# A change to a kernel

A Trainium2 kernel in Tile. Each change is traced through the code before it is run; then its result is given, and at the end why.

## The inputs

From the reference program:

~~~python
D_MODEL = 1024
BATCH = 1
SEQ = 512
DEPTH = 2
N_META = 16
BLOCK = 128
PAD = BLOCK - N_META
SSM_GROUPS = 16
SSM_GROUP_CH = 16
SSM_WIDTH = SSM_GROUPS * SSM_GROUP_CH
SSM_STATE = 64
SWA_HEADS = 8
SWA_KV_HEADS = 2
HEAD_DIM = 64
WINDOW = 128
SWA_WIDTH = SWA_HEADS * HEAD_DIM
SWA_KV_WIDTH = SWA_KV_HEADS * HEAD_DIM
MLA_HEADS = 4
MLA_Q_RANK = 192
MLA_KV_RANK = 128
MLA_NOPE = 64
MLA_ROPE = 32
MLA_V = 64
MLA_WIDTH = MLA_HEADS * MLA_V
ROPE_THETA = 10000.0
MIX_WIDTH = SSM_WIDTH + SWA_WIDTH + MLA_WIDTH
IN_WIDTH = SSM_WIDTH + SWA_WIDTH + 2 * SWA_KV_WIDTH + MLA_Q_RANK + MLA_KV_RANK + MLA_ROPE
IN_SPLITS = (SSM_WIDTH,
             SSM_WIDTH + SWA_WIDTH,
             SSM_WIDTH + SWA_WIDTH + SWA_KV_WIDTH,
             SSM_WIDTH + SWA_WIDTH + 2 * SWA_KV_WIDTH,
             SSM_WIDTH + SWA_WIDTH + 2 * SWA_KV_WIDTH + MLA_Q_RANK,
             SSM_WIDTH + SWA_WIDTH + 2 * SWA_KV_WIDTH + MLA_Q_RANK + MLA_KV_RANK)
D_FF = 4 * D_MODEL
EPS = 1e-6
~~~

The reference program's inputs, by name, type and shape:

~~~text
x: float32 [1, 512, 1024]
meta_tokens: float32 [16, 1024]
norm_pre_mix: float32 [2, 1024]
norm_post_mix: float32 [2, 1024]
norm_pre_mlp: float32 [2, 1024]
norm_post_mlp: float32 [2, 1024]
w_in: float32 [2, 1024, 1376]
w_out: float32 [2, 1024, 1024]
norm_heads: float32 [2, 1024]
ssm_a_re: float32 [2, 16, 64]
ssm_a_im: float32 [2, 16, 64]
ssm_log_step: float32 [2, 16]
ssm_b_re: float32 [2, 16, 64, 16]
ssm_b_im: float32 [2, 16, 64, 16]
ssm_c_re: float32 [2, 16, 16, 64]
ssm_c_im: float32 [2, 16, 16, 64]
ssm_d: float32 [2, 256]
ssm_w_glu: float32 [2, 256, 256]
ssm_b_glu: float32 [2, 256]
swa_sinks: float32 [2, 8]
mla_q_norm: float32 [2, 192]
mla_kv_norm: float32 [2, 128]
mla_w_uq: float32 [2, 192, 384]
mla_w_uk: float32 [2, 128, 256]
mla_w_uv: float32 [2, 128, 256]
w_mlp_up: float32 [2, 1024, 4096]
w_mlp_down: float32 [2, 4096, 1024]
~~~

## The kernel

This version passes the check below. Parts that the changes do not touch are left out, as marked.

~~~python
import math
from contextlib import ExitStack
import numpy as np
import concourse.bass as bass
import concourse.bacc as bacc
import concourse.tile as tile
from concourse import mybir
from concourse._compat import with_exitstack
from concourse.bass_utils import run_bass_kernel_spmd
F32 = mybir.dt.float32
F32R = mybir.dt.float32r
BF16 = mybir.dt.bfloat16
I32 = mybir.dt.int32
AF = mybir.ActivationFunctionType
ALU = mybir.AluOpType
PSUM = bass.MemoryType.PSUM
P = 128
D = 1024
KD = 8
DEPTH = 2
NM = 16
T = 528
H0 = (0, 272)
HN = (272, 256)
NB_IN, NB_OUT, NCH = 11, 8, 4
NB = NB_IN + NB_OUT + 2 * 8 * NCH
FULL_IN = ()
FULL_OUT = ()
FULL_C0 = ()
RS = ((2.4, 1.5), (0.75, 2.2))
RA = ((2.76, 2.5), (0.92, 3.5))
CU = 6
WB = (11, 0)
NF = 9
FL = (4, 4)
HP = 100
HW = 50
TLS = False
CD = (3, 5)
CA = (0, 0)
CZ = (1, 3)
CL = 4
TAB = 72
SLOT = 4352
KVW = 4448
EPS = 1e-6
NEG = -1e30
MAGIC = float(1.5 * 2 ** 23)
MAGIC13 = float(1.5 * 2 ** 10)
TWO_PI = 6.283185
GC = 0.7978845608028654
CLAMP = 44.0
SMALL = {}
# ... lines 54 to 58 left out
NSMALL = _o
@with_exitstack
def hybrid(ctx, tc, xT, wblk, small, wglu, wuq, wukv, bD, cD, ident_d, bias_d, tbias_d, mask_d, rope_d, tau_d, outT):
    nc = tc.nc
    V, S, PE = nc.vector, nc.scalar, nc.tensor
    cp = ctx.enter_context(tc.tile_pool(name="cp", bufs=1))
    slot = ctx.enter_context(tc.tile_pool(name="slot", bufs=4))
    mem = ctx.enter_context(tc.tile_pool(name="mem", bufs=1))
    wraw = ctx.enter_context(tc.tile_pool(name="wraw", bufs=4))
    wsp = ctx.enter_context(tc.tile_pool(name="wsp", bufs=3))
    wk = ctx.enter_context(tc.tile_pool(name="wk", bufs=1))
    nt = ctx.enter_context(tc.tile_pool(name="nt", bufs=1))
    tiny = ctx.enter_context(tc.tile_pool(name="tiny", bufs=4))
    psd = ctx.enter_context(tc.tile_pool(name="psd", bufs=2, space=PSUM))
    psm = ctx.enter_context(tc.tile_pool(name="psm", bufs=1, space=PSUM))
    uid = [0]
    def mk(pool, shape, dt, tag, **kw):
        uid[0] += 1
        return pool.tile(shape, dt, tag=tag, name=f"{tag}_{uid[0]}", **kw)
    def mk_slot(dt):
        return mk(slot, [P, SLOT], dt, "slot")
    def mk_hl():
        return mk_slot(F32R)[:, :4352].rearrange("p (x k t) -> p x k t", x=2, k=KD)
    def f32(ap):
        return ap.bitcast(F32)
    def const(src, shape, dt, nm):
        t = cp.tile(shape, dt, tag=nm, name=nm)
        nc.gpsimd.dma_start(out=t, in_=src)
        return t
    h = [cp.tile([P, KD, HN[i]], F32, tag=f"h{i}", name=f"h{i}") for i in range(2)]
# ... lines 89 to 94 left out
    ones = cp.tile([P, 1], F32, tag="ones", name="ones")
    V.memset(ones, 1.0)
    epst = cp.tile([P, 1], F32, tag="epst", name="epst")
# ... lines 98 to 102 left out
    def sm(l, nm, j=None):
        o, w = SMALL[nm]
        return small_sb[l][:, o:o + w] if j is None else small_sb[l][:, o + j:o + j + 1]
    def act(out, in_, func=AF.Copy, **kw):
        S.activation(out, in_, func, **kw)
    def load_half(l, b, q):
        raw = mk(wraw, [P, 4 * P], F32, "raw")
        nc.sync.dma_start(out=raw, in_=wblk[l * NB + b, q])
        w = mk(wsp, [P, 2, 4, P], F32R, "w")
        hi = w[:, 0].rearrange("p k m -> p (k m)")
        with tc.high_priority(offset=HW):
            act(hi, raw)
            V.tensor_tensor(w[:, 1].rearrange("p k m -> p (k m)"), raw, f32(hi), op=ALU.subtract)
        return w
    flip = [0]
    def gemm(l, b, srcs):
        if len(srcs) == 2:
            flip[0] ^= 1
        if len(srcs) == 2 and flip[0]:
            pair = mk(psm, [P, 2, 512], F32, "bu")
            pss = [pair[:, 0], pair[:, 1]]
        else:
            pss = [mk(psd, [P, 512], F32, "d") for _ in srcs]
        exact = srcs[0][0].dtype == F32
        for q in range(2):
            if exact:
                raw = mk(wraw, [P, 4 * P], F32, "raw")
                nc.sync.dma_start(out=raw, in_=wblk[l * NB + b, q])
                for (a, n), ps in zip(srcs, pss):
                    for k in range(4):
                        PE.matmul(ps[:, :n], lhsT=raw[:, k * P:(k + 1) * P], rhs=a[:, 4 * q + k, :n],
                                  start=q + k == 0, stop=q + k == 4)
                continue
            w = load_half(l, b, q)
            for (a, n), ps in zip(srcs, pss):
                i = 12 * q
                for wi, ai in ((0, 0), (0, 1), (1, 0)):
                    for k in range(4):
                        PE.matmul(ps[:, :n], lhsT=w[:, wi, k, :], rhs=a[:, ai, 4 * q + k, :n], start=i == 0, stop=i == 23)
                        i += 1
        return pss
    def split(hi, lo, src, gain=None):
        if gain is None:
            act(hi, src)
            V.tensor_tensor(lo, src, f32(hi), op=ALU.subtract)
        else:
            act(hi, src, scale=gain)
            V.scalar_tensor_tensor(lo, src, gain, f32(hi), op0=ALU.mult, op1=ALU.subtract)
    def rows(*tiles):
        return [t[:, i] for t in tiles for i in range(t.shape[1])]
    def chain_tmp():
        return rows(mk(nt, [P, 3, 272], F32, "ch"))
    def tmp_p():
        return mk(wk, [P, 2, 272], F32, "wP", bufs=3)
    def tmp_q():
        return mk(wk, [P, 2, 272], F32, "wQ", bufs=2)
    def mix_tmp(s5):
        if s5:
            return rows(tmp_p(), tmp_q())
        return rows(mk(wk, [P, 3, 272], F32, "am"))
    def sumsq(tm, src, nk, n):
        acc = tm[0][:, :n]
        for k in range(nk):
            if k == 0:
                act(acc, src(k), AF.Square)
            else:
                sq = tm[1 + k % 2][:, :n]
                act(sq, src(k), AF.Square)
                V.tensor_tensor(acc, acc, sq, op=ALU.add)
        return acc
    def colsum(acc, n, tag, second=None):
        ps = mk(psd if tag == "d" else psm, [P, 512], F32, tag)
        PE.matmul(ps[:, :n], lhsT=ones[:, 0:1].to_broadcast([P, P]), rhs=acc, start=True, stop=second is None)
        if second is not None:
            PE.matmul(ps[:, :n], lhsT=ones[:96, 0:1].to_broadcast([96, P]), rhs=second, start=False, stop=True)
        return ps[:, :n]
    def rsqrt(tm, x, n, dim, out=None):
        r, t = tm[1][:, :n], tm[2][:, :n]
        act(r, x, AF.Ln, scale=1.0 / dim, bias=epst[:, 0:1])
        act(r, r, AF.Exp, scale=-0.5)
        act(t, r, AF.Square)
        V.scalar_tensor_tensor(t, x, dim * EPS, t, op0=ALU.add, op1=ALU.mult)
        V.tensor_scalar(t, t, -0.5 / dim, 1.5, op0=ALU.mult, op1=ALU.add)
        V.tensor_tensor(r if out is None else out, r, t, op=ALU.mult)
        return r
    def recip(tm, c, x, n, dim):
        t = tm[2][:, :n]
        act(c, x, AF.Ln, scale=1.0 / dim, bias=epst[:, 0:1])
        act(c, c, AF.Exp, scale=-1.0)
        V.scalar_tensor_tensor(t, x, dim * EPS, c, op0=ALU.add, op1=ALU.mult)
        V.tensor_scalar(t, t, -1.0 / dim, 2.0, op0=ALU.mult, op1=ALU.add)
        V.tensor_tensor(c, c, t, op=ALU.mult)
    def exp_acc(out, x, scratch):
        n, nf = scratch
        V.tensor_scalar(x, x, -85.0, 85.0, op0=ALU.max, op1=ALU.min)
        V.tensor_scalar(n, x, 1.4426950408889634, MAGIC, op0=ALU.mult, op1=ALU.add)
        V.tensor_scalar(n, n, MAGIC, None, op0=ALU.subtract)
        V.scalar_tensor_tensor(out, n, -0.693359375, x, op0=ALU.mult, op1=ALU.add)
        V.scalar_tensor_tensor(out, n, 2.12194440e-4, out, op0=ALU.mult, op1=ALU.add)
        V.tensor_scalar(nf, out, 1.0 / 5040, 1.0 / 720, op0=ALU.mult, op1=ALU.add)
        for c in (1.0 / 120, 1.0 / 24, 1.0 / 6, 0.5, 1.0, 1.0):
            V.tensor_tensor(nf, nf, out, op=ALU.mult)
            V.tensor_scalar(nf, nf, c, None, op0=ALU.add)
        ni = mk(tiny, [P, 8], I32, "ni", bufs=1)
        V.tensor_scalar(ni, n, 127.0, float(2 ** 23), op0=ALU.add, op1=ALU.mult)
        V.tensor_tensor(out, nf, ni.bitcast(F32), op=ALU.mult)
    def s5_prep(L):
        l = L["l"]
        t8 = lambda nm: mk(tiny, [P, 8], F32, nm, bufs=1)
        a, b, s1, s2 = t8("pa"), t8("pb"), t8("ps1"), t8("ps2")
        step, r, phi, plo = t8("pstep"), t8("pr"), t8("phi"), t8("plo")
        V.tensor_copy(a, sm(l, "lstep"))
        exp_acc(step, a, (s1, s2))
        V.tensor_tensor(a, sm(l, "are"), step, op=ALU.mult)
        exp_acc(r, a, (s1, s2))
        V.tensor_tensor(a, sm(l, "aim"), step, op=ALU.mult)
        V.tensor_scalar(a, a, 1.0 / (2 * math.pi), None, op0=ALU.mult)
        V.tensor_scalar(b, a, MAGIC, None, op0=ALU.add)
        V.tensor_scalar(b, b, MAGIC, None, op0=ALU.subtract)
        V.tensor_tensor(a, a, b, op=ALU.subtract)
        V.tensor_scalar(b, a, MAGIC13, None, op0=ALU.add)
        V.tensor_scalar(phi, b, MAGIC13, None, op0=ALU.subtract)
        V.tensor_tensor(plo, a, phi, op=ALU.subtract)
        tab = mk(mem, [P, 2, 8, TAB], F32, "tab")
        tau = tmp_p()[:, 0, :TAB]
        if l == 0:
            with tc.high_priority():
                nc.sync.dma_start(out=tau, in_=tau_d)
        else:
            nc.gpsimd.dma_start(out=tau, in_=tau_d)
        taub = tau.unsqueeze(1).to_broadcast([P, 4, TAB])
        for i0 in range(0, 8, 4):
# ... lines 235 to 238 left out
            V.scalar_tensor_tensor(x, km, MAGIC, x, op0=ALU.subtract, op1=ALU.subtract)
            V.tensor_tensor(km, taub, plo[:, i0:i0 + 4].unsqueeze(2).to_broadcast([P, 4, TAB]), op=ALU.mult)
            V.tensor_tensor(x, km, x, op=ALU.subtract)
            V.tensor_scalar(km, x, MAGIC, None, op0=ALU.add)
            V.scalar_tensor_tensor(x, km, MAGIC, x, op0=ALU.subtract, op1=ALU.subtract)
        act(tab[:, 0], tab[:, 1], AF.Sin, scale=TWO_PI / 2)
        last = S.activation(tab[:, 1], tab[:, 1], AF.Sin, scale=-TWO_PI)
        pre = tc.keep_in_program_order(S.preload_act_table_set("natural_log_exp_and_others"))
        ctx.enter_context(tc.issue_after(pre.ins))
        x = tab[:, 0]
        act(x, x, AF.Square)
        V.tensor_scalar(x, x, -2.0, 1.0, op0=ALU.mult, op1=ALU.add)
        ar, ai = sm(l, "are"), sm(l, "aim")
        nr, den, cr, ci, r4 = t8("nr"), t8("den"), t8("cr"), t8("ci"), t8("pr4")
# ... lines 253 to 255 left out
        V.tensor_scalar(nr, lr, 1.0, None, op0=ALU.subtract)
        V.tensor_tensor(li, r, tab[:, 1, :, 0], op=ALU.mult)
        V.tensor_tensor(r4, r, r, op=ALU.mult)
        V.tensor_tensor(r4, r4, r4, op=ALU.mult)
        V.tensor_tensor(a, ar, ar, op=ALU.mult)
        V.tensor_tensor(b, ai, ai, op=ALU.mult)
        V.tensor_tensor(a, a, b, op=ALU.add)
        V.reciprocal(den, a)
        V.tensor_tensor(a, nr, ar, op=ALU.mult)
        V.tensor_tensor(b, li, ai, op=ALU.mult)
        V.tensor_tensor(cr, a, b, op=ALU.add)
        V.tensor_tensor(cr, cr, den, op=ALU.mult)
        V.tensor_tensor(a, li, ar, op=ALU.mult)
        V.tensor_tensor(b, nr, ai, op=ALU.mult)
        V.tensor_tensor(ci, a, b, op=ALU.subtract)
        V.tensor_tensor(ci, ci, den, op=ALU.mult)
        def flat(t, n):
            return t.rearrange("p a t -> p (a t)")[:, :n]
        def cmul(dst, src, fr, fi, iq):
            ni = iq.stop - iq.start
            pq = flat(tmp_q(), 128 * ni)
            p4, q4 = (pq[:, 64 * ni * e:64 * ni * e + 64 * ni].rearrange("p (c i j) -> p c i j", c=2, i=ni) for e in range(2))
            frb = fr[:, iq].unsqueeze(2).to_broadcast([P, ni, 32])
            fib = fi[:, iq].unsqueeze(2).to_broadcast([P, ni, 32])
            for c in range(2):
                V.tensor_tensor(p4[:, c], src[c], frb, op=ALU.mult)
                V.tensor_tensor(q4[:, c], src[c], fib, op=ALU.mult)
            V.tensor_tensor(dst[0], p4[:, 0], q4[:, 1], op=ALU.subtract)
            V.tensor_tensor(dst[1], p4[:, 1], q4[:, 0], op=ALU.add)
        vt = mk(mem, [P, CL, 2, 8, 32], F32, "vt")
        wt = mk(mem, [P, 2, 8, P], F32, "wt")
        tt = mk(mem, [P, 8, CL, 32], F32, "tt")
        rs = mk(mem, [P, 8 * 68], F32, "rs")
        braw = flat(tmp_p(), 512).rearrange("p (c i j) -> p c i j", c=2, i=8)
        nc.gpsimd.dma_start(out=braw, in_=bD[l])
        nc.gpsimd.dma_start(out=vt[:, CL - 1], in_=cD[l])
        nc.gpsimd.memset(tt, 0.0)
        nci = chain_tmp()[0][:, :256].rearrange("p (i j) -> p i j", i=8)
        V.tensor_scalar(nci, vt[:, CL - 1, 1], -1.0, None, op0=ALU.mult)
        t3 = mk(psm, [P, 512], F32, "y")
        for i0 in range(0, 8, 4):
            iq = slice(i0, i0 + 4)
            ws = [flat(tmp_p(), 512).rearrange("p (i s j) -> p i s j", i=4, s=CL) for _ in range(2)]
            at = lambda m: [w[:, :, CL - 1 - m, :] for w in ws]
            cmul(at(0), [braw[:, c, iq] for c in range(2)], cr, ci, iq)
            for m in range(1, CL):
                cmul(at(m), at(m - 1), lr, li, slice(i0, i0 + 4))
            for c in range(2):
                ps = mk(psm, [P, 512], F32, "pt")
                for j in range(4):
                    PE.transpose(ps[:, j * P:(j + 1) * P], ws[c][:, j].rearrange("p a b -> p (a b)"), ident)
                act(wt[:, c, iq, :], ps.rearrange("p (j m) -> p j m", j=4))
            for j in range(4):
                i = i0 + j
                for c, rhs in enumerate((vt[:, CL - 1, 0, i, :], nci[:, i, :])):
                    PE.matmul(t3[:, 32 * i:32 * i + 32], lhsT=ws[c][:, j].rearrange("p a b -> p (a b)"), rhs=rhs,
                              start=c == 0, stop=c == 1)
        t3v = t3[:, :256].rearrange("p (i j) -> p i j", i=8)
        act(tt[:, :, 3, :], t3v)
        for so in range(3):
            for q in range(so + 1):
                f = 32 * (q + 3 - so)
                act(tt[32 * q:32 * q + 32, :, so, :], t3v[f:f + 32])
        for m in range(CL):
            for i0 in range(0, 8, 4):
                iq = slice(i0, i0 + 4)
                cmul([vt[:, m, c, iq] for c in range(2)], [vt[:, (m - 1) % CL, c, iq] for c in range(2)], lr, li, iq)
        L["s5"] = dict(r4=r4, rs=rs, tab=tab, wt=wt, vt=vt, tt=tt)
    def norm_in(l, hf, n, tag):
        with tc.high_priority(offset=HP):
            return norm_in_(l, hf, n, tag)
    def norm_in_(l, hf, n, tag):
        a, _ = gains(l, hf, 0, n, "g_in", (l, hf) in FULL_IN)
        tm = chain_tmp()
        acc = sumsq(tm, lambda k: h[hf][:, k, :n], KD, n)
        r = mk(nt, [P, 272], F32, "rc", bufs=2)
        rsqrt(tm, colsum(acc, n, tag), n, D, r[:, :n])
        return a, r
    def gains(l, hf, o, n, gn, full):
        if full:
            two = mk_slot(F32)
            a, a2 = (two[:, 2176 * i:2176 * i + 2176].rearrange("p (k t) -> p k t", k=KD) for i in range(2))
        else:
            a = mk_hl()
        for k in range(KD):
            if full:
                act(a[:, k, :n], h[hf][:, k, o:o + n], scale=sm(l, gn, k))
            else:
                split(a[:, 0, k, :n], a[:, 1, k, :n], h[hf][:, k, o:o + n], sm(l, gn, k))
        return (a, a2) if full else (a, None)
    def new_layer(l):
        L = dict(l=l)
        kv_ = mk(mem, [P, KVW], F32, "kv")
        L["kh"] = kv_[:96, :4 * T].rearrange("p (d t) -> p d t", d=4)
        L["k2"] = kv_[:, 4 * T:6 * T].rearrange("p (d t) -> p d t", d=2)
        L["vm"] = kv_[:, 6 * T:6 * T + 1280].rearrange("p (t c) -> p t c", t=5)
        L["vs"] = mk(mem, [P, 5, P], F32, "vs")
        for kv in range(2):
            o = 64 * (1 - kv)
            nc.gpsimd.memset(L["k2"][o:o + 64, kv, :], 0.0)
        nc.gpsimd.memset(L["vm"][:, 0], 0.0)
        nc.gpsimd.memset(L["vs"][:, 0], 0.0)
        return L
    def w_in(L, hf, ar, M):
        l, n, t0 = L["l"], HN[hf], H0[hf]
        a, r = ar
        def scaled(out, ps):
            V.tensor_tensor(out, ps, r[:, :out.shape[1]], op=ALU.mult)
        M["hf"] = hf
        M["y"] = mk(mem, [P, KD, 272], F32, f"big{hf}")
        qq = mk_slot(F32)
        M["q"] = qq[:, 0:1088]
        M["qh"] = qq[:, 1088:2176].rearrange("p (d t) -> p d t", d=4)
        M["u"] = qq[:, 2176:2720].rearrange("p (k t) -> p k t", k=2)
        M["cq"] = qq[:, 2720:3264].rearrange("p (k t) -> p k t", k=2)
        M["ckv"] = qq[:, 3264:3536]
        M["v"] = qq[:, 3536:3808]
        M["rope"] = qq[:, 3808:4352].rearrange("p (k t) -> p k t", k=2)
        nc.gpsimd.dma_start(out=M["rope"][:, :, :n], in_=rope_d[:, :, t0:t0 + n])
        nc.gpsimd.memset(M["cq"][64:96, 1, :n], 0.0)
        for b in range(NB_IN):
            if l + hf == 0 and b == NF:
                a, _ = gains(l, hf, 0, n, "g_in", False)
            ps, = gemm(l, b, [(a, n)])
            if b < 2:
                V.tensor_tensor(M["u"][:, b, :n].rearrange("p (q k) -> p k q", q=CL),
                                ps[:, :n].rearrange("p (k q) -> p k q", q=CL),
                                r[:, :n].rearrange("p (k q) -> p k q", q=CL), op=ALU.mult)
            elif b == 2:
                scaled(M["ckv"][:, :n], ps[:, :n])
            elif b == 3:
                t = [x[:, :n] for x in chain_tmp()]
                scaled(t[2], ps[:, :n])
                act(M["cq"][0:64, 1, :n], t[2][0:64])
                V.tensor_tensor(t[0][64:96], t[2][64:96], M["rope"][64:96, 0, :n], op=ALU.mult)
                V.tensor_tensor(t[1][96:128], t[2][96:128], M["rope"][96:128, 1, :n], op=ALU.mult)
                act(t[2][64:96], t[1][96:128])
                V.tensor_tensor(t[0][64:96], t[0][64:96], t[2][64:96], op=ALU.add)
                act(L["kh"][64:96, :, t0:t0 + n], t[0][64:96].unsqueeze(1).to_broadcast([32, 4, n]))
            elif b == 4:
                scaled(M["cq"][:, 0, :n], ps[:, :n])
            elif b == 5:
                t = chain_tmp()
                scaled(t[0][:, :n], ps[:, :n])
                for kv in range(2):
                    p = slice(64 * kv, 64 * kv + 64)
                    act(L["k2"][p, kv, t0:t0 + n], t[0][p, :n])
            elif b < 10:
                g = b - 6
                qm = M["q"][:, :1024].rearrange("p (t g c) -> p t g c", t=2, g=4)[:, :, g, :]
                c0 = n - 256
                V.tensor_tensor(qm, ps[:, c0:n].rearrange("p (t c) -> p t c", t=2),
                                r[:, c0:n].rearrange("p (t c) -> p t c", t=2), op=ALU.mult)
                if c0 and l < DEPTH - 1:
                    scaled(M["q"][:, 1024 + NM * g:1024 + NM * g + NM], ps[:, :NM])
            else:
                scaled(M["v"][:, :n], ps[:, :n])
            yield
    def finish(L, M, a0, a1, s5):
        l, hf = L["l"], M["hf"]
        o0, m = span(l, hf)
        y = M["y"]
        if "mixed" not in M:
            M["mixed"] = mk_slot(F32)[:, :2176].rearrange("p (k t) -> p k t", k=KD) if (l, hf) in FULL_OUT else mk_hl()
        mx_ = M["mixed"]
        tm = mix_tmp(s5)
        acc = sumsq(tm, lambda k: y[:, a0 + k, o0:o0 + m], a1 - a0, m)
        r = rsqrt(tm, colsum(acc, m, "y" if s5 else "o"), m, 128 * (a1 - a0))
        yield 1.5
        for k in range(a0, a1):
            t = y[:, k, o0:o0 + m]
            if (l, hf) in FULL_OUT:
                V.scalar_tensor_tensor(mx_[:, k, :m], t, sm(l, "g_heads", k), r, op0=ALU.mult, op1=ALU.mult)
                yield 0.4
                continue
            V.tensor_tensor(t, t, r, op=ALU.mult)
            split(mx_[:, 0, k, :m], mx_[:, 1, k, :m], t, sm(l, "g_heads", k))
            yield 0.7
    def s5_half(L, M):
        l, hf = L["l"], M["hf"]
        n = HN[hf]
        K = n // CL
        y, s5 = M["y"], L["s5"]
        tab, rs, r4 = s5["tab"], s5["rs"], s5["r4"]
        rv = rs[:, :8 * K].rearrange("p (i k) -> p i k", i=8)
        V.tensor_copy(rv, r4.unsqueeze(2).to_broadcast([P, 8, K]))
        V.memset(rv[:, :, 0:1], 0.0)
        if hf == 0:
            s5["sv"] = mk(mem, [P, 2, 8], F32, "sv")
        sv = s5["sv"]
        u4 = mk(wk, [P, 2, 272], F32, "u3")
        for o in range(2):
            ups = mk(psm, [P, 512], F32, "y")
# ... lines 449 to 455 left out
        def iv(t):
            return t[:, :, :n].rearrange("p c (i k) -> p c i k", i=4)
        for o in range(2):
# ... lines 459 to 471 left out
            if hf == 1:
                it = mk(tiny, [P, 2, 4], F32, "init", bufs=1)
                for c in range(2):
                    V.tensor_tensor(it[:, c], sv[:, c, iq], r4[:, iq], op=ALU.mult)
                    w0 = iv(w_)[:, c, :, 0]
                    V.tensor_tensor(w0, w0, it[:, c], op=ALU.subtract if c else ALU.add)
            yield 2.7
            for c in range(2):
                V.tensor_tensor_scan(v_[:, c, :n], rs[:, 4 * o * K:4 * o * K + n], w_[:, c, :n], 0.0, op0=ALU.mult, op1=ALU.add)
            q_ = tmp_q()
            V.tensor_tensor(iv(w_), iv(v_), cb, op=ALU.mult)
            V.tensor_tensor(iv(q_), iv(v_), sb, op=ALU.mult)
            wv, qv, xv = iv(w_), iv(q_), iv(x_)
            if hf == 0:
                V.memset(xv[:, :, :, 0:1], 0.0)
# ... lines 487 to 509 left out
        e_, w_ = tmp_p()[:, :, :n], tmp_q()[:, :, :n]
        act(e_, yv, AF.Square)
        V.tensor_scalar(w_, e_, 0.044715, 1.0, op0=ALU.mult, op1=ALU.add)
        V.tensor_tensor(w_, w_, yv, op=ALU.mult)
        V.tensor_scalar(w_, w_, -CLAMP / (2 * GC), None, op0=ALU.max)
        act(e_, w_, AF.Exp, scale=-2 * GC)
# ... lines 516 to 519 left out
        V.tensor_tensor(z, yv, e_, op=ALU.mult)
# ... lines 521 to 525 left out
        act(e_, w_, AF.Exp, scale=-1.0)
# ... lines 527 to 533 left out
    def softmax(heads, n, scale, sink):
        mx, nm, dn = (mk(tiny, [P, 4], F32, x) for x in ("mx", "nm", "dn"))
        ns = len(heads)
        for j, (s_, pieces, bias_, init) in enumerate(heads):
# ... lines 538 to 546 left out
        for j, (s_, _, _, _) in enumerate(heads):
            act(s_[:, :n], s_[:, :n], AF.Exp, bias=nm[:, j:j + 1], accum_out=dn[:, j:j + 1])
        if sink is not None:
            V.tensor_tensor(dn[:, :ns], dn[:, :ns], es[:, :ns], op=ALU.add)
        V.reciprocal(dn[:, :ns], dn[:, :ns])
        for j, (s_, _, _, _) in enumerate(heads):
            act(s_[:, :n], s_[:, :n], scale=dn[:, j:j + 1])
    def attn_half(L, M):
        l, hf = L["l"], M["hf"]
        n, t0 = HN[hf], H0[hf]
        y = M["y"]
        full = [(1, NM, P), (2, NM + P, P)] if hf == 0 else [(3, 0, P), (4, P, P)]
        kvt = ([(0, 0, NM)] if hf == 0 else []) + full
        wkv = mk(wk, [P, 2, 256], F32, "ph", bufs=2)
        nc.gpsimd.dma_start(out=wkv, in_=wukv[l])
        tm = mix_tmp(False)
# ... lines 563 to 574 left out
            PE.matmul(vp[:w, :256], lhsT=cc[:, o:o + w], rhs=wkv[:, 1, :], start=True, stop=True)
            act(L["vm"][:w, kt, :], vp[:w, :256])
        yield 0.5
        wq = []
        for k in range(2):
            wq.append(mk(wk, [P, 512], F32, "ph", bufs=2))
            nc.gpsimd.dma_start(out=wq[k], in_=wuq[l, :, k])
        tm = mix_tmp(False)
# ... lines 583 to 599 left out
        for hd in range(4):
            act(M["qh"][64:96, hd, :n], tm[0][32 * hd:32 * hd + 32, :n])
        yield 1.0
        vt = mk(psm, [P, 512], F32, "s")
        for i, (kt, o, w) in enumerate(full):
            PE.transpose(vt[:, P * i:P * i + P], M["v"][:, o:o + P], ident)
        act(L["vs"][:, full[0][0]:full[0][0] + 2, :], vt[:, 0:256].rearrange("p (t c) -> p t c", t=2))
        if hf == 0:
            PE.transpose(vt[:NM, 256:256 + P], M["v"][:, 0:NM], ident)
            act(L["vs"][:NM, 0, :], vt[:NM, 256:256 + P])
        yield 0.3
        head = hf == 0 and l < DEPTH - 1
        units = [("swa", j, o, g) for j, o, _ in full for g in range(4)] + ([("swah", 0, 0, 0)] if head else [])
        nswa = len(units)
        units += [("mla", j, o, p) for j, o, _ in full for p in range(2)] + ([("mlah", 0, 0, 0)] if head else [])
        def score():
            return mk(psm, [P, 512], F32, "s")
        def first(u):
            kind, j, o, g = u
            s_ = mk(wk, [P, 544], F32, "s_", bufs=2)
            if kind == "swa":
                ks, nk = (0, NM + P) if j == 1 else (NM + P * (j - 2), 2 * P)
                sp = score()
                c0 = 512 * ((j - 1) % 2) + P * g
                PE.matmul(sp[:, :2 * nk].rearrange("p (e k) -> p e k", e=2), lhsT=M["q"][:, c0:c0 + P],
                          rhs=L["k2"][:, :, ks:ks + nk], start=True, stop=True)
                vs = [s_[:, nk * e:nk * e + nk] for e in range(2)]
                softmax([(vs[e], lambda e=e: [(sp[:, nk * e:nk * e + nk], 0, nk)], bias[:, 4 * e + g, 256 - nk:],
                          sm(l, "sink", 4 * e + g)) for e in range(2)], nk, 0.125,
                        sm(l, "sink").rearrange("p (e g) -> p g e", e=2)[:, g])
                return vs
            if kind == "swah":
                sp = score()
                for e in range(2):
                    PE.matmul(sp[64 * e:64 * e + 64, :NM], lhsT=M["q"][:, 1024:1088], rhs=L["k2"][:, e, 0:NM],
                              start=True, stop=True, tile_position=(0, 64 * e))
                softmax([(s_, lambda: [(sp[:, :NM], 0, NM)], tbias, L["tsink"][:, 0:1])], NM, 0.125, L["tsink"])
                return [s_]
            if kind == "mlah":
                sp = score()
                for hd in range(4):
                    PE.matmul(sp[32 * hd:32 * hd + 32, :NM], lhsT=M["qh"][0:96, hd, 0:32], rhs=L["kh"][:, hd, 0:NM],
                              start=True, stop=True, tile_position=(0, 32 * hd))
                softmax([(s_, lambda: [(sp[:, :NM], 0, NM)], tmask, -3.0e38)], NM, 96.0 ** -0.5, None)
                return [s_]
            nk = NM + P * j
            if 2 * nk <= 544:
                vs = [s_[:, nk * e:nk * e + nk] for e in range(2)]
            else:
                vs = [s_, mk(wk, [P, 544], F32, "s_", bufs=2)]
            cuts = [0, nk] if nk <= 512 else [0, nk // 2, nk]
            shared = score() if 2 * nk <= 512 else None
            def pieces(e):
                for c0, c1 in zip(cuts, cuts[1:]):
                    sp = score()[:, :c1 - c0] if shared is None else shared[:, nk * e:nk * e + nk]
                    PE.matmul(sp, lhsT=M["qh"][0:96, 2 * g + e, o:o + P], rhs=L["kh"][:, 2 * g + e, c0:c1], start=True, stop=True)
                    yield sp, c0, c1
            softmax([(vs[e], lambda e=e: pieces(e), mask[:, T - nk:T], -3.0e38) for e in range(2)], nk, 96.0 ** -0.5, None)
            return vs
# ... lines 659 to 681 left out
        def third(u, ph):
# ... lines 683 to 697 left out
            for i, (kt, pp) in enumerate(ph):
                for e in range(2):
                    v = L["vs"][:, kt, 64 * e:64 * e + 64] if kind == "swa" else L["vm"][:, kt, 64 * (2 * g + e):64 * (2 * g + e) + 64]
                    PE.matmul(ops[64 * e:64 * e + 64, :P], lhsT=v, rhs=pp[:, P * e:P * e + P], start=i == 0, stop=i == len(ph) - 1,
                              tile_position=(0, 64 * e))
            act(y[:, (2 if kind == "swa" else 6) + g, o:o + P], ops[:, :P])
        pend = []
        for ui, u in enumerate(units + [None, None]):
            if u is not None:
                pend.append([u, first(u), None])
                yield 0.9 if u[0] != "mla" else 0.4 + 0.3 * u[1]
            if ui >= 1 and ui - 1 < len(units):
                x = pend[ui - 1]
                x[2] = second(x[0], x[1])
# ... lines 712 to 718 left out
    def span(l, hf):
        o = NM if (l == DEPTH - 1 and hf == 0) else 0
        return o, HN[hf] - o
    def residual(l, hf, src, r, gn):
        o, n = span(l, hf)
        for k in range(KD):
            V.tensor_tensor(src[:, k, :n], src[:, k, :n], r[:, :n], op=ALU.mult)
            V.scalar_tensor_tensor(h[hf][:, k, o:o + n], src[:, k, :n], sm(l, gn, k), h[hf][:, k, o:o + n],
                                   op0=ALU.mult, op1=ALU.add)
    def tail_sinks(l):
        ts = mk(mem, [P, 1], F32, "tsink")
        for kv in range(2):
            for g in range(4):
                o = SMALL["sink"][0] + 4 * kv + g
                nc.gpsimd.dma_start(out=ts[64 * kv + 16 * g:64 * kv + 16 * g + 16, :], in_=small[l][:16, o:o + 1])
        return ts
    def w_out(l, hf, mixed, o, b0, b1):
        n = span(l, hf)[1]
        for b in range(b0, b1):
            ps, = gemm(l, NB_IN + b, [(mixed, n)])
            act(o[:, b, :n], ps[:, :n])
            yield
    def obuf(hf):
        return mk(mem, [P, KD, 272], F32, f"big{hf}")
    def chain_mid(l, hf, ob, tag):
        with tc.high_priority(offset=HP):
            return chain_mid_(l, hf, ob, tag)
# ... lines 746 to 751 left out
        full = (l, hf) in FULL_C0
# ... lines 753 to 757 left out
        return dict(a=a, rc=rc, ac=obuf(hf), n=n, full=full, room=room)
    def resplit(l, hf, x):
        if x["full"]:
            o, n = span(l, hf)
            x["a"], _ = gains(l, hf, o, n, "g_mlp", False)
            x["full"] = False
    def up(l, c, st, b0=0, b1=8):
# ... lines 765 to 767 left out
        for b in range(b0, b1):
            pss = gemm(l, NB_IN + NB_OUT + 16 * c + b, [(x["a"], x["n"]) for x in st])
            for x, ps in zip(st, pss):
                n = x["n"]
                f = mk(nt, [P, 272], F32, "rl", bufs=2)
                act(f[:, :n], ps[:, :n], AF.Relu)
                if x["full"]:
                    act(x["f"][:, b, :n], f[:, :n], AF.Square)
                    continue
                act(f[:, :n], f[:, :n], AF.Square)
                split(x["f"][:, 0, b, :n], x["f"][:, 1, b, :n], f[:, :n])
            yield
    def down(l, c, st, b0=0, b1=8):
        for b in range(b0, b1):
            pss = gemm(l, NB_IN + NB_OUT + 16 * c + 8 + b, [(x["f"], x["n"]) for x in st])
            for x, ps in zip(st, pss):
                n, ac = x["n"], x["ac"]
                if c == 0:
                    act(ac[:, b, :n], ps[:, :n])
                else:
                    V.tensor_tensor(ac[:, b, :n], ps[:, :n], ac[:, b, :n], op=ALU.add)
            yield
    def chain_end(l, hf, x, tag):
        with tc.high_priority(offset=HP):
            return chain_end_(l, hf, x, tag)
    def chain_end_(l, hf, x, tag):
        n, ac, rc = x["n"], x["ac"], x["rc"]
        tm = chain_tmp()
        acc = sumsq(tm, lambda k: ac[:, k, :n], KD, n)
        ps = colsum(acc, n, tag)
        c2 = tm[0][:, :n]
        act(c2, rc[:, :n], AF.Square)
        V.tensor_tensor(c2, ps, c2, op=ALU.mult)
        r = rsqrt(tm, c2, n, D)
        V.tensor_tensor(r, r, rc[:, :n], op=ALU.mult)
        residual(l, hf, ac, r, "g_pmlp")
    def run(*gens):
        for g in gens:
            for _ in g:
                pass
    def weave(main, sides):
        due = [0.0 for _ in sides]
        for ready in main:
            for i, (g, rate, gate) in enumerate(sides):
                if ready < gate:
                    continue
                due[i] += rate
                while due[i] > 0:
                    c = next(g, None)
                    due[i] = -1e9 if c is None else due[i] - c
        live = [g for g, _, _ in sides]
        while live:
            live = [g for g in live if next(g, None) is not None]
    def staged(stage, gen):
        for _ in gen:
            yield stage
    layers = [None] * DEPTH
    def seq(*gens):
        for g in gens:
            yield from g
    def mlp(l, c0, c1, st):
        for c in range(c0, c1):
            yield from up(l, c, st)
            yield from down(l, c, st)
    def behind(l, c0, c1, x):
        yield from mlp(l, c0, min(c1, NCH), [x])
        if c1 < NCH:
            o, n = span(l, 1)
            x["full"] = True
            x["a"], x["room"] = gains(l, 1, o, n, "g_mlp", True)
            yield from mlp(l, c1, NCH, [x])
    def take(g, n):
        for _ in range(n):
            next(g, None)
    late = None
    for l in range(DEPTH):
        aA = norm_in(l, 0, HN[0], "o")
        L = layers[l] = new_layer(l)
        M = [{}, {}]
        if late:
            take(late, CU)
        run(w_in(L, 0, aA, M[0]))
        if l == 0:
            nc.sync.dma_start(out=h[1], in_=xT[1][:, :, :HN[1]])
        s5_prep(L)
        L["tsink"] = tail_sinks(l)
        A, winB = {}, []
        def startB(tag):
            if late:
                chain_end(l - 1, 1, B, tag)
            winB.append(w_in(L, 1, norm_in(l, 1, HN[1], tag), M[1]))
        def s1():
            if late:
                yield from staged(0, late)
            if WB[l]:
                startB("d")
                for _ in range(WB[l]):
                    next(winB[0])
                    yield 0
        weave(s1(), ((s5_half(L, M[0]), RS[l][0], 0), (attn_half(L, M[0]), RA[l][0], 0)))
        def s2():
            if not winB:
                startB("y")
            s5_ok = 3 if WB[l] == NB_IN else 2 if WB[l] >= 2 else 1
            o = obuf(0)
            yield from staged(s5_ok, w_out(l, 0, M[0]["mixed"], o, 0, 8))
            A.update(chain_mid(l, 0, o, "d" if WB[l] == NB_IN else "o"))
            yield from staged(s5_ok, winB[0])
            for c in range(CA[l]):
                yield from staged(3, mlp(l, c, c + 1, [A]))
            yield from staged(3, up(l, CA[l], [A]))
            yield from staged(3, down(l, CA[l], [A], 0, CD[l]))
# ... lines 880 to 882 left out
        B = chain_mid(l, 1, o, "o")
        run(down(l, CA[l], [A], CD[l], 8))
        resplit(l, 0, A)
        run(mlp(l, 0, 1, [B]))
        resplit(l, 1, B)
        run(mlp(l, 1, CA[l] + 1, [B]))
        run(mlp(l, CA[l] + 1, CZ[l], [A, B]), mlp(l, CZ[l], NCH, [A]))
        chain_end(l, 0, A, "o")
        if l == DEPTH - 1:
            nc.sync.dma_start(out=outT[:, :, 0:256], in_=h[0][:, :, NM:])
        late = behind(l, CZ[l], FL[l], B)
    run(late)
    chain_end(DEPTH - 1, 1, B, "o")
    for k in range(0, KD, 2):
# ... lines 897 to 917 left out
def _consts():
# ... lines 919 to 934 left out
    rope = np.stack([np.tile(np.concatenate([c, c]), (4, 1)), np.tile(np.concatenate([-s, s]), (4, 1))], 1).astype(np.float32)
    steps = np.concatenate([np.arange(1, CL), CL * np.arange(TAB - CL + 1)])
    tau = np.tile(steps.astype(np.float32)[None], (P, 1))
    return ident, bias, tb, mask, rope, tau
def kernel(**inp):
# ... lines 940 to 945 left out
    xT = np.zeros((2, P, KD, 272), f)
    for i in range(2):
        xT[i, :, :, :HN[i]] = x[:, :, H0[i]:H0[i] + HN[i]]
    def tiles(w, nm):
        return w.reshape(KD, P, nm, P).transpose(2, 1, 0, 3).reshape(nm, P, KD * P)
    blk = []
    for l in range(DEPTH):
        blk.append(tiles(inp["w_in"][l][:, cols], NB_IN))
# ... lines 954 to 960 left out
    def put(l, nm, a):
        o, w = SMALL[nm]
        small[l, :a.shape[0], o:o + a.shape[1]] = a
# ... lines 964 to 968 left out
    for l in range(DEPTH):
# ... lines 970 to 978 left out
        put(l, "sink", np.tile(inp["swa_sinks"][l][None], (P, 1)))
# ... lines 980 to 996 left out
    args = [nc.dram_tensor("in_" + k, v.shape, mybir.dt.from_np(v.dtype), kind="ExternalInput").ap() for k, v in arrays.items()]
    out = nc.dram_tensor("out_0", (P, KD, 512), F32, kind="ExternalOutput").ap()
# ... lines 999 to 1004 left out
~~~

## The check

Each version is built for the chip and then run in the instruction-level simulator with its race detector on. The run must end, and the outputs must be finite and agree with the reference within bounds. A version can fail by a data race, a semaphore race, a deadlock, NaN or inf, wrong values, a read of memory that it has not written, or a refusal by the build. The simulator fills memory that was never written with NaN and refuses most reads of bytes that still belong to an earlier tile. Tile gives a tile its slot at its first write; tiles of one tag take their slots in the order in which the code first writes them, while other ready work may be reordered; a deadlock over slots is found when the kernel is built. The race detector takes semaphore waits and drains, with what follows from them, as order. Queue order serves between TensorE's matmuls and transposes, except in the row-tile case below; on another engine it does not order a compute instruction's write after an earlier compute instruction's read, whatever the distance. It also counts as data races, when nothing orders them, two engines on one PSUM bank and 32-partition quadrant, reads included; two matmuls from different row tiles of one tiling mode into one bank and quadrant; and two Pool instructions in which different Q7 cores both read or both write the same 16 partitions, the cores being counted from each operand's start partition. A wait on an engine's compute instruction covers its earlier compute instructions. Most reads of SBUF or PSUM bytes last written under another tensor's name are refused, padding included.

## Change 1, to the kernel above

~~~diff
--- before.py
+++ after.py
@@ -24,13 +24,15 @@
 HN = (272, 256)
 NB_IN, NB_OUT, NCH = 11, 8, 4
 NB = NB_IN + NB_OUT + 2 * 8 * NCH
-FULL_IN = ()
+FULL_IN = ((0, 0),)
 FULL_OUT = ()
 FULL_C0 = ()
-RS = ((2.4, 1.5), (0.75, 2.2))
-RA = ((2.76, 2.5), (0.92, 3.5))
+RS = ((1.6, 0.5), (0.8, 0.8))
+RP = 0.25
+RA = ((0.8, 1.6), (0.35, 1.2))
+ORD = ((2, 3, 4, 5, 10, 6, 7, 8, 9, 0, 1), (0, 1, 2, 3, 4, 5, 10, 6, 7, 8, 9))
 CU = 6
-WB = (11, 0)
+WB = (10, 0)
 NF = 9
 FL = (4, 4)
 HP = 100
@@ -65,7 +67,7 @@
     slot = ctx.enter_context(tc.tile_pool(name="slot", bufs=4))
     mem = ctx.enter_context(tc.tile_pool(name="mem", bufs=1))
     wraw = ctx.enter_context(tc.tile_pool(name="wraw", bufs=4))
-    wsp = ctx.enter_context(tc.tile_pool(name="wsp", bufs=3))
+    wsp = ctx.enter_context(tc.tile_pool(name="wsp", bufs=4))
     wk = ctx.enter_context(tc.tile_pool(name="wk", bufs=1))
     nt = ctx.enter_context(tc.tile_pool(name="nt", bufs=1))
     tiny = ctx.enter_context(tc.tile_pool(name="tiny", bufs=4))
@@ -153,7 +155,7 @@
     def chain_tmp():
         return rows(mk(nt, [P, 3, 272], F32, "ch"))
     def tmp_p():
-        return mk(wk, [P, 2, 272], F32, "wP", bufs=3)
+        return mk(wk, [P, 2, 272], F32, "wP", bufs=2)
     def tmp_q():
         return mk(wk, [P, 2, 272], F32, "wQ", bufs=2)
     def mix_tmp(s5):
@@ -207,14 +209,17 @@
         V.tensor_scalar(ni, n, 127.0, float(2 ** 23), op0=ALU.add, op1=ALU.mult)
         V.tensor_tensor(out, nf, ni.bitcast(F32), op=ALU.mult)
     def s5_prep(L):
+        yield 0.0
         l = L["l"]
         t8 = lambda nm: mk(tiny, [P, 8], F32, nm, bufs=1)
         a, b, s1, s2 = t8("pa"), t8("pb"), t8("ps1"), t8("ps2")
         step, r, phi, plo = t8("pstep"), t8("pr"), t8("phi"), t8("plo")
         V.tensor_copy(a, sm(l, "lstep"))
         exp_acc(step, a, (s1, s2))
+        yield 3.0
         V.tensor_tensor(a, sm(l, "are"), step, op=ALU.mult)
         exp_acc(r, a, (s1, s2))
+        yield 3.0
         V.tensor_tensor(a, sm(l, "aim"), step, op=ALU.mult)
         V.tensor_scalar(a, a, 1.0 / (2 * math.pi), None, op0=ALU.mult)
         V.tensor_scalar(b, a, MAGIC, None, op0=ALU.add)
@@ -223,6 +228,7 @@
         V.tensor_scalar(b, a, MAGIC13, None, op0=ALU.add)
         V.tensor_scalar(phi, b, MAGIC13, None, op0=ALU.subtract)
         V.tensor_tensor(plo, a, phi, op=ALU.subtract)
+        yield 1.2
         tab = mk(mem, [P, 2, 8, TAB], F32, "tab")
         tau = tmp_p()[:, 0, :TAB]
         if l == 0:
@@ -241,6 +247,7 @@
             V.tensor_tensor(x, km, x, op=ALU.subtract)
             V.tensor_scalar(km, x, MAGIC, None, op0=ALU.add)
             V.scalar_tensor_tensor(x, km, MAGIC, x, op0=ALU.subtract, op1=ALU.subtract)
+            yield 3.0
         act(tab[:, 0], tab[:, 1], AF.Sin, scale=TWO_PI / 2)
         last = S.activation(tab[:, 1], tab[:, 1], AF.Sin, scale=-TWO_PI)
         pre = tc.keep_in_program_order(S.preload_act_table_set("natural_log_exp_and_others"))
@@ -269,6 +276,7 @@
         V.tensor_tensor(b, nr, ai, op=ALU.mult)
         V.tensor_tensor(ci, a, b, op=ALU.subtract)
         V.tensor_tensor(ci, ci, den, op=ALU.mult)
+        yield 4.0
         def flat(t, n):
             return t.rearrange("p a t -> p (a t)")[:, :n]
         def cmul(dst, src, fr, fi, iq):
@@ -285,12 +293,11 @@
         vt = mk(mem, [P, CL, 2, 8, 32], F32, "vt")
         wt = mk(mem, [P, 2, 8, P], F32, "wt")
         tt = mk(mem, [P, 8, CL, 32], F32, "tt")
-        rs = mk(mem, [P, 8 * 68], F32, "rs")
         braw = flat(tmp_p(), 512).rearrange("p (c i j) -> p c i j", c=2, i=8)
         nc.gpsimd.dma_start(out=braw, in_=bD[l])
         nc.gpsimd.dma_start(out=vt[:, CL - 1], in_=cD[l])
         nc.gpsimd.memset(tt, 0.0)
-        nci = chain_tmp()[0][:, :256].rearrange("p (i j) -> p i j", i=8)
+        nci = vt[:, 0, 1]
         V.tensor_scalar(nci, vt[:, CL - 1, 1], -1.0, None, op0=ALU.mult)
         t3 = mk(psm, [P, 512], F32, "y")
         for i0 in range(0, 8, 4):
@@ -310,17 +317,20 @@
                 for c, rhs in enumerate((vt[:, CL - 1, 0, i, :], nci[:, i, :])):
                     PE.matmul(t3[:, 32 * i:32 * i + 32], lhsT=ws[c][:, j].rearrange("p a b -> p (a b)"), rhs=rhs,
                               start=c == 0, stop=c == 1)
+            yield 7.0
         t3v = t3[:, :256].rearrange("p (i j) -> p i j", i=8)
         act(tt[:, :, 3, :], t3v)
         for so in range(3):
             for q in range(so + 1):
                 f = 32 * (q + 3 - so)
                 act(tt[32 * q:32 * q + 32, :, so, :], t3v[f:f + 32])
+        yield 0.5
         for m in range(CL):
             for i0 in range(0, 8, 4):
                 iq = slice(i0, i0 + 4)
                 cmul([vt[:, m, c, iq] for c in range(2)], [vt[:, (m - 1) % CL, c, iq] for c in range(2)], lr, li, iq)
-        L["s5"] = dict(r4=r4, rs=rs, tab=tab, wt=wt, vt=vt, tt=tt)
+            yield 3.4
+        L["s5"] = dict(r4=r4, tab=tab, wt=wt, vt=vt, tt=tt)
     def norm_in(l, hf, n, tag):
         with tc.high_priority(offset=HP):
             return norm_in_(l, hf, n, tag)
@@ -343,8 +353,7 @@
             else:
                 split(a[:, 0, k, :n], a[:, 1, k, :n], h[hf][:, k, o:o + n], sm(l, gn, k))
         return (a, a2) if full else (a, None)
-    def new_layer(l):
-        L = dict(l=l)
+    def open_layer(L):
         kv_ = mk(mem, [P, KVW], F32, "kv")
         L["kh"] = kv_[:96, :4 * T].rearrange("p (d t) -> p d t", d=4)
         L["k2"] = kv_[:, 4 * T:6 * T].rearrange("p (d t) -> p d t", d=2)
@@ -355,13 +364,12 @@
             nc.gpsimd.memset(L["k2"][o:o + 64, kv, :], 0.0)
         nc.gpsimd.memset(L["vm"][:, 0], 0.0)
         nc.gpsimd.memset(L["vs"][:, 0], 0.0)
-        return L
     def w_in(L, hf, ar, M):
         l, n, t0 = L["l"], HN[hf], H0[hf]
         a, r = ar
         def scaled(out, ps):
             V.tensor_tensor(out, ps, r[:, :out.shape[1]], op=ALU.mult)
-        M["hf"] = hf
+        M["hf"], M["done"] = hf, set()
         M["y"] = mk(mem, [P, KD, 272], F32, f"big{hf}")
         qq = mk_slot(F32)
         M["q"] = qq[:, 0:1088]
@@ -373,8 +381,8 @@
         M["rope"] = qq[:, 3808:4352].rearrange("p (k t) -> p k t", k=2)
         nc.gpsimd.dma_start(out=M["rope"][:, :, :n], in_=rope_d[:, :, t0:t0 + n])
         nc.gpsimd.memset(M["cq"][64:96, 1, :n], 0.0)
-        for b in range(NB_IN):
-            if l + hf == 0 and b == NF:
+        for bi, b in enumerate(ORD[hf]):
+            if l + hf == 0 and bi == NF:
                 a, _ = gains(l, hf, 0, n, "g_in", False)
             ps, = gemm(l, b, [(a, n)])
             if b < 2:
@@ -410,7 +418,13 @@
                     scaled(M["q"][:, 1024 + NM * g:1024 + NM * g + NM], ps[:, :NM])
             else:
                 scaled(M["v"][:, :n], ps[:, :n])
-            yield
+            M["done"].add(b)
+            yield cost(l, hf, FULL_IN, n) if bi < NF or l + hf else cost(l, hf, (), n)
+    def cost(l, hf, full, n):
+        return 8 * (0.42 * 4 * n + 3 if (l, hf) in full else 1.26 * n + 28) / 1e3
+    def wait(M, *need):
+        while not set(need) <= M.get("done", set()):
+            yield None
     def finish(L, M, a0, a1, s5):
         l, hf = L["l"], M["hf"]
         o0, m = span(l, hf)
@@ -432,14 +446,12 @@
             split(mx_[:, 0, k, :m], mx_[:, 1, k, :m], t, sm(l, "g_heads", k))
             yield 0.7
     def s5_half(L, M):
+        yield from wait(M, 0, 1)
         l, hf = L["l"], M["hf"]
         n = HN[hf]
         K = n // CL
         y, s5 = M["y"], L["s5"]
-        tab, rs, r4 = s5["tab"], s5["rs"], s5["r4"]
-        rv = rs[:, :8 * K].rearrange("p (i k) -> p i k", i=8)
-        V.tensor_copy(rv, r4.unsqueeze(2).to_broadcast([P, 8, K]))
-        V.memset(rv[:, :, 0:1], 0.0)
+        tab, r4 = s5["tab"], s5["r4"]
         if hf == 0:
             s5["sv"] = mk(mem, [P, 2, 8], F32, "sv")
         sv = s5["sv"]
@@ -475,9 +487,13 @@
                     V.tensor_tensor(it[:, c], sv[:, c, iq], r4[:, iq], op=ALU.mult)
                     w0 = iv(w_)[:, c, :, 0]
                     V.tensor_tensor(w0, w0, it[:, c], op=ALU.subtract if c else ALU.add)
+            rs = mk(mem, [P, 4 * 68], F32, "rs")
+            rv = rs[:, :n].rearrange("p (i k) -> p i k", i=4)
+            V.tensor_copy(rv, r4[:, iq].unsqueeze(2).to_broadcast([P, 4, K]))
+            V.memset(rv[:, :, 0:1], 0.0)
             yield 2.7
             for c in range(2):
-                V.tensor_tensor_scan(v_[:, c, :n], rs[:, 4 * o * K:4 * o * K + n], w_[:, c, :n], 0.0, op0=ALU.mult, op1=ALU.add)
+                V.tensor_tensor_scan(v_[:, c, :n], rs[:, :n], w_[:, c, :n], 0.0, op0=ALU.mult, op1=ALU.add)
             q_ = tmp_q()
             V.tensor_tensor(iv(w_), iv(v_), cb, op=ALU.mult)
             V.tensor_tensor(iv(q_), iv(v_), sb, op=ALU.mult)
@@ -552,6 +568,7 @@
         for j, (s_, _, _, _) in enumerate(heads):
             act(s_[:, :n], s_[:, :n], scale=dn[:, j:j + 1])
     def attn_half(L, M):
+        yield from wait(M, 2)
         l, hf = L["l"], M["hf"]
         n, t0 = HN[hf], H0[hf]
         y = M["y"]
@@ -575,6 +592,7 @@
             PE.matmul(vp[:w, :256], lhsT=cc[:, o:o + w], rhs=wkv[:, 1, :], start=True, stop=True)
             act(L["vm"][:w, kt, :], vp[:w, :256])
         yield 0.5
+        yield from wait(M, 3, 4)
         wq = []
         for k in range(2):
             wq.append(mk(wk, [P, 512], F32, "ph", bufs=2))
@@ -600,6 +618,7 @@
         for hd in range(4):
             act(M["qh"][64:96, hd, :n], tm[0][32 * hd:32 * hd + 32, :n])
         yield 1.0
+        yield from wait(M, 10)
         vt = mk(psm, [P, 512], F32, "s")
         for i, (kt, o, w) in enumerate(full):
             PE.transpose(vt[:, P * i:P * i + P], M["v"][:, o:o + P], ident)
@@ -609,7 +628,7 @@
             act(L["vs"][:NM, 0, :], vt[:NM, 256:256 + P])
         yield 0.3
         head = hf == 0 and l < DEPTH - 1
-        units = [("swa", j, o, g) for j, o, _ in full for g in range(4)] + ([("swah", 0, 0, 0)] if head else [])
+        units = [("swa", j, o, g) for g in range(4) for j, o, _ in full] + ([("swah", 0, 0, 0)] if head else [])
         nswa = len(units)
         units += [("mla", j, o, p) for j, o, _ in full for p in range(2)] + ([("mlah", 0, 0, 0)] if head else [])
         def score():
@@ -704,6 +723,7 @@
         pend = []
         for ui, u in enumerate(units + [None, None]):
             if u is not None:
+                yield from wait(M, 5, *([6 + u[3]] if u[0] == "swa" else [6, 7, 8, 9]))
                 pend.append([u, first(u), None])
                 yield 0.9 if u[0] != "mla" else 0.4 + 0.3 * u[1]
             if ui >= 1 and ui - 1 < len(units):
@@ -737,7 +757,7 @@
         for b in range(b0, b1):
             ps, = gemm(l, NB_IN + b, [(mixed, n)])
             act(o[:, b, :n], ps[:, :n])
-            yield
+            yield cost(l, hf, FULL_OUT, n)
     def obuf(hf):
         return mk(mem, [P, KD, 272], F32, f"big{hf}")
     def chain_mid(l, hf, ob, tag):
@@ -776,7 +796,7 @@
                     continue
                 act(f[:, :n], f[:, :n], AF.Square)
                 split(x["f"][:, 0, b, :n], x["f"][:, 1, b, :n], f[:, :n])
-            yield
+            yield sum(cost(0, 0, ((0, 0),) if x["full"] else (), x["n"]) for x in st)
     def down(l, c, st, b0=0, b1=8):
         for b in range(b0, b1):
             pss = gemm(l, NB_IN + NB_OUT + 16 * c + 8 + b, [(x["f"], x["n"]) for x in st])
@@ -786,7 +806,7 @@
                     act(ac[:, b, :n], ps[:, :n])
                 else:
                     V.tensor_tensor(ac[:, b, :n], ps[:, :n], ac[:, b, :n], op=ALU.add)
-            yield
+            yield sum(cost(0, 0, ((0, 0),) if x["full"] else (), x["n"]) for x in st)
     def chain_end(l, hf, x, tag):
         with tc.high_priority(offset=HP):
             return chain_end_(l, hf, x, tag)
@@ -807,21 +827,26 @@
                 pass
     def weave(main, sides):
         due = [0.0 for _ in sides]
-        for ready in main:
+        for ready, us in main:
             for i, (g, rate, gate) in enumerate(sides):
                 if ready < gate:
                     continue
-                due[i] += rate
+                due[i] += rate * us
                 while due[i] > 0:
-                    c = next(g, None)
-                    due[i] = -1e9 if c is None else due[i] - c
-        live = [g for g, _, _ in sides]
-        while live:
-            live = [g for g in live if next(g, None) is not None]
+                    c = next(g, -1.0)
+                    if c is None:
+                        due[i] = 0.0
+                    else:
+                        due[i] = due[i] - c if c >= 0 else -1e9
+        for g, _, _ in sides:
+            for c in g:
+                assert c is not None
     def staged(stage, gen):
-        for _ in gen:
-            yield stage
-    layers = [None] * DEPTH
+        for us in gen:
+            yield stage, us
+    layers = [dict(l=l) for l in range(DEPTH)]
+    for L in layers:
+        L["prep"] = s5_prep(L)
     def seq(*gens):
         for g in gens:
             yield from g
@@ -842,14 +867,13 @@
     late = None
     for l in range(DEPTH):
         aA = norm_in(l, 0, HN[0], "o")
-        L = layers[l] = new_layer(l)
+        L = layers[l]
+        open_layer(L)
         M = [{}, {}]
         if late:
             take(late, CU)
-        run(w_in(L, 0, aA, M[0]))
-        if l == 0:
-            nc.sync.dma_start(out=h[1], in_=xT[1][:, :, :HN[1]])
-        s5_prep(L)
+        winA = w_in(L, 0, aA, M[0])
+        wA = next(winA)
         L["tsink"] = tail_sinks(l)
         A, winB = {}, []
         def startB(tag):
@@ -857,18 +881,21 @@
                 chain_end(l - 1, 1, B, tag)
             winB.append(w_in(L, 1, norm_in(l, 1, HN[1], tag), M[1]))
         def s1():
+            yield 0, wA
+            yield from staged(0, winA)
+            if l == 0:
+                nc.sync.dma_start(out=h[1], in_=xT[1][:, :, :HN[1]])
             if late:
                 yield from staged(0, late)
             if WB[l]:
                 startB("d")
                 for _ in range(WB[l]):
-                    next(winB[0])
-                    yield 0
-        weave(s1(), ((s5_half(L, M[0]), RS[l][0], 0), (attn_half(L, M[0]), RA[l][0], 0)))
+                    yield 0, next(winB[0])
+        weave(s1(), ((seq(L["prep"], s5_half(L, M[0])), RS[l][0], 0), (attn_half(L, M[0]), RA[l][0], 0)))
         def s2():
             if not winB:
                 startB("y")
-            s5_ok = 3 if WB[l] == NB_IN else 2 if WB[l] >= 2 else 1
+            s5_ok = 3
             o = obuf(0)
             yield from staged(s5_ok, w_out(l, 0, M[0]["mixed"], o, 0, 8))
             A.update(chain_mid(l, 0, o, "d" if WB[l] == NB_IN else "o"))
@@ -886,7 +913,8 @@
         run(mlp(l, 0, 1, [B]))
         resplit(l, 1, B)
         run(mlp(l, 1, CA[l] + 1, [B]))
-        run(mlp(l, CA[l] + 1, CZ[l], [A, B]), mlp(l, CZ[l], NCH, [A]))
+        rest = seq(mlp(l, CA[l] + 1, CZ[l], [A, B]), mlp(l, CZ[l], NCH, [A]))
+        weave(staged(0, rest), ((layers[l + 1]["prep"], RP, 0),) if l < DEPTH - 1 else ())
         chain_end(l, 0, A, "o")
         if l == DEPTH - 1:
             nc.sync.dma_start(out=outT[:, :, 0:256], in_=h[0][:, :, NM:])
~~~

### Trace

1. Hunks in diff order.
- Constants: `FULL_IN` takes (0,0); `RS`, `RA`, `WB` change; `RP` and `ORD` are new.
- `wsp` goes from 3 to 4 buffers; tag "wP" goes from `bufs=3` to `bufs=2`.
- `s5_prep` becomes a generator with yields; `rs` leaves it; `nci` moves from tag "ch" to `vt[:, 0, 1]`.
- `new_layer` becomes `open_layer(L)`.
- `w_in` walks `ORD[hf]` and fills `M["done"]`; `cost` and `wait` are new.
- `s5_half` makes `rs` per octave as [P, 272], tag "rs" in `mem`; it waits on blocks 0 and 1.
- `attn_half` gains waits, and the swa units run g outermost.
- `w_out`, `up`, `down`, `weave` and `staged` carry costs.
- The driver weaves `L["prep"]` with w_in, or with the previous layer's MLP.

2. `FULL_IN = ((0, 0),)`. Is the full path well formed? `gains` takes one F32 slot, cut at 0 and 2176, and writes `a[:, k, :n]` for k = 0..7. `gemm` then sees `srcs[0][0].dtype == F32` and runs `rhs=a[:, 4 * q + k, :n]`, with start at q+k = 0 and stop only at q = 1, k = 3. All operands are SBUF F32 written before the read. At bi = 9, `gains(..., False)` makes a split pair for blocks 0 and 1. Slots in use: a, `qq`, and the new pair, three of four. Nothing fails here.

3. Space. A "w" tile is 2·4·128·4 = 4096 bytes, so wsp grows by 4096. A "wP" tile is 2·272·4 = 2176 bytes, so one fewer saves 2176. "rs" falls from 2176 to 1088. Net growth is 832 bytes; the whole total cannot be formed from the printed lines.

4. "wP" with two slots. Which tiles of the tag are alive together in `s5_prep`? First `tau = tmp_p()[:, 0, :TAB]`, read inside the `i0` loop for the tables (lines 235–238 are left out), and last read before the Sin activations. Then:
`braw = flat(tmp_p(), 512)...` written by `nc.gpsimd.dma_start(out=braw, in_=bD[l])`.
Then, inside `for i0 in range(0, 8, 4)`:
`ws = [flat(tmp_p(), 512)... for _ in range(2)]`
and `cmul(at(0), [braw[:, c, iq] for c in range(2)], cr, ci, iq)`.

5. First trip, i0 = 0. `braw` holds one slot from its DMA. `cmul` writes products of `braw[:, c, 0:4]` to tmp_q tile 1. Then `V.tensor_tensor(dst[0], ...)` is the first write of ws[0], which takes the second slot once tau is released. Next `V.tensor_tensor(dst[1], ...)` is the first write of ws[1] and needs a third slot. Only two exist.

6. Can either holder be released before that write? ws[0] has later readers: `cmul(at(m), at(m - 1), ...)` for m = 1..3, the transposes of `ws[c]`, and the t3 matmuls. The m = 1 `cmul` also reads ws[1] as `src[1]`, so the chain behind ws[0] cannot finish before ws[1] is written. `braw` is read again on the trip i0 = 4, as `braw[:, c, 4:8]`, so its release waits for those reads.

7. Could the i0 = 4 reads of `braw` be moved ahead? They write a fresh tmp_q tile, tag "wQ", `bufs=2`. On the i0 = 0 trip `cmul` runs four times, giving wQ tiles 1 to 4; the i0 = 4 trip's first is tile 5. Tiles of one tag are first written in code order. Tile 1 is read by the blocked `dst[1]` instruction (`p4[:, 1]`, `q4[:, 0]`), so it is not released. Tile 2 may take the other wQ slot, since its first product needs only ws[0]. Tile 3 then has no slot: tile 1 waits on ws[1], and two of tile 2's remaining products read ws[1]. So tile 5 cannot be reached, and no reordering frees `braw`.

8. Does the new weaving alter this? The yields in the prep only place other instructions between; the trip's `cmul` calls lie between `yield 4.0` and `yield 7.0` with no yield inside. The tiles made by `tmp_p()` in `s5_half` come after the prep in `seq(L["prep"], s5_half(L, M[0]))`. With three buffers the trio `braw`, ws[0], ws[1] fitted exactly, and on i0 = 4 the earlier pair was released. With two, the cycle is: ws[1]'s first write needs a slot; `braw`'s slot needs the i0 = 4 reads; those need wQ slots that need ws[1].

9. `nci = vt[:, 0, 1]`. Does anything overwrite it early? It is written from `vt[:, CL - 1, 1]` after the cD DMA and read by the t3 matmuls. The final m = 0 `cmul` writes `vt[:, 0, c]` from `vt[:, 3, c]`; Tile orders that write after the PE reads of the same tile. This closes.

10. Per-octave `rs`. `rs[:, :n]` has i = 4 and k = K, with 4K = n (272 or 256). `tensor_copy` and `memset` write all n columns that the scan reads. A second `mk` under bufs=1 waits for the first scans, which do not depend on it. No fault.

11. Waits. `ORD[0]` begins with 2 and ends with 0, 1; `wait` yields None, and `weave` then sets due to 0 and moves on. `s1` drains `winA`, so all eleven blocks of M[0] are marked done before the final loop's `assert c is not None`. For M[1], lines 880–882 are left out, so its weave is not judged. The scores of the swa units need only blocks 5 and 6+g, which `"q"` and `"k2"` get from those blocks.

12. Early prep of layer 1. It reuses `tab`, `wt`, `vt`, `tt` under bufs=1 while layer 0's MLP is traced, after layer 0's `s5_half` calls by the visible order; the release then waits only on instructions already traced. `t3` (tag "y") stays open across `yield 7.0`; the layer 0 main in that phase is `up`/`down`, which take "d" or "bu". No cycle appears there.

13. Weighing. The dominant finding is steps 4 to 8: three "wP" tiles must live together and two slots exist, on every schedule, already in layer 0. Nothing else printed comes ahead of it; the unformed space sum grows by only 832 bytes. The forecast is that slot allocation finds a deadlock when the kernel is built.

Verdict before the run: it deadlocks (chance of passing: 3 in 100).

### Result

The version deadlocked.

~~~text
DeadlockException: Deadlock detected!
Tile vt_945_5711 (needed by I-5716, InstDMACopy from kernel.py::298) is waiting for a slot of tag 'vt' of pool 'mem' (bufs=1); all of that tag's slots are held by vt_48_349.
Tile tt_947_5713 (needed by I-5717, InstMemset from kernel.py::299) is waiting for a slot of tag 'tt' of pool 'mem' (bufs=1); all of that tag's slots are held by tt_50_351.
Tile kv_1109_6865 (needed by I-6867, InstMemset from kernel.py::364) is waiting for a slot of tag 'kv' of pool 'mem' (bufs=1); all of that tag's slots are held by kv_5_144.
Tile vs_1110_6866 (needed by I-6870, InstMemset from kernel.py::366) is waiting for a slot of tag 'vs' of pool 'mem' (bufs=1); all of that tag's slots are held by vs_6_145.
Tile tsink_1155_7152 (needed by I-7153, InstDMACopy from kernel.py::753) is waiting for a slot of tag 'tsink' of pool 'mem' (bufs=1); all of that tag's slots are held by tsink_12_168.
Tile rs_232_1262 (needed by I-1263, InstTensorCopy from kernel.py::492) is waiting for a slot of tag 'rs' of pool 'mem' (bufs=1); all of that tag's slots are held by rs_200_1054.
Tile wP_54_359 (needed by I-366, InstTensorTensor from kernel.py::292) is waiting for a slot of tag 'wP' of pool 'wk' (bufs=2); all of that tag's slots are held by wP_51_352, wP_53_358.
Tile s_121_690 (needed by I-691, InstMatmult from kernel.py::643) is waiting for a slot of tag 's' of pool 'psm' (bufs=1); all of that tag's slots are held by s_112_659.
Tile s__111_658 (needed by I-664, InstCustomDveAnt from kernel.py::555) is waiting for a slot of tag 's_' of pool 'wk' (bufs=2); all of that tag's slots are held by s__92_586, s__98_604.
Tile pr4_907_5452 (needed by I-5457, InstTensorTensor from kernel.py::265) is waiting for a slot of tag 'pr4' of pool 'tiny' (bufs=1); all of that tag's slots are held by pr4_46_330.
[cut]
~~~

## Trying a fix

Steps 4 to 8 already found this fault. The message's wP_54, needed at kernel.py::292, is ws[1]; the holders wP_51 and wP_53 are `braw` and ws[0]. A repair must keep `braw` off "wP"; `vt[:, 1]` has its shape and is idle until m = 1.

~~~diff
--- before.py
+++ after.py
@@ -294,5 +294,5 @@
         wt = mk(mem, [P, 2, 8, P], F32, "wt")
         tt = mk(mem, [P, 8, CL, 32], F32, "tt")
-        braw = flat(tmp_p(), 512).rearrange("p (c i j) -> p c i j", c=2, i=8)
+        braw = vt[:, 1]
         nc.gpsimd.dma_start(out=braw, in_=bD[l])
         nc.gpsimd.dma_start(out=vt[:, CL - 1], in_=cD[l])
~~~

The pair ws[0], ws[1] now fits two "wP" slots, and no bytes are added. `braw` is overwritten only by the m = 1 `cmul`, after its reads, and does not touch `nci` in `vt[:, 0, 1]`. What remains is what the deadlock hid: "wP" use in the left-out lines of `s5_half`, and the weave's order over other tags. Two likely suffice; passing is somewhat likelier than not. Chance of passing: 66 in 100.

The patched version passed the check.

The run confirms the cause: with `braw` in `vt[:, 1]` the build ends and the check passes; the patched version was not run on a chip. The patch cures the fault and keeps two "wP" buffers. "A repair must keep `braw` off "wP"" is too strong: a third buffer also holds the trio, if space allows. The forecast's "wP" use in `s5_half` rested on left-out lines.

## Why change 1 failed

The rule is the stated one: a tile takes its slot at its first write, and the slot frees only after its last access, so the tiles of one tag that are live together may not outnumber its `bufs`. Before the change, `bufs=3` protected these lines by holding the trio exactly. The waits listed for the other tags followed from this one, since moving `braw` alone let the build end.

On a chip. The build stops while the instructions are being ordered, so no program exists and nothing reaches a chip.

The trace in hindsight. Steps 5 to 7 decided it, and they hold: 3 tiles against 2 slots, then the "wQ" count that shuts off the i0 = 4 trip. Step 4 leaned on left-out lines for the readers of `tau`, which was not among the holders printed. Step 11 left M[1] open, and step 12 took the position of layer 0's later `s5_half` from partly hidden lines; the patched version's pass shows no fault at either place.

To carry over. When a change lowers the `bufs` of a shared tag, or makes more of its tiles live at once, count at each use the tiles of that tag that are live together, a loop-long input such as `braw` included, and check whether, with all slots taken, some holder can be released without the next first write.
